# A change to a kernel

A Trainium2 kernel in raw Bass. Each change is traced through the code before it is run; then its result is given, and at the end why.

## The inputs

From the reference program:

~~~python
D_MODEL = 1024
BATCH = 1
SEQ = 1024
DEPTH = 1
GRID_W = 64
EPS = 1e-6
SSD_HEADS = 16
SSD_HEADDIM = 64
D_SSD = SSD_HEADS * SSD_HEADDIM
SSD_GROUPS = 4
SSD_HPG = SSD_HEADS // SSD_GROUPS
SSD_STATE = 128
SSD_CHUNK = 128
CONV_W = 5
D_XBC = D_SSD + 2 * SSD_GROUPS * SSD_STATE
NA_HEADS = 16
NA_HEADDIM = 64
D_NA = NA_HEADS * NA_HEADDIM
NA_KH = 8
NA_KW = 16
NA_QB = 16
NA_KB = NA_QB + NA_KW
PEER_HEADS = 8
PEER_NKEYS = 128
PEER_EXPERTS = PEER_NKEYS * PEER_NKEYS
PEER_TOPK = 16
PEER_DKEY = 256
PEER_DHALF = PEER_DKEY // 2
PEER_CHUNK = 128
IN_SIZES = (D_SSD, D_XBC, SSD_HEADS, SSD_HEADS, 3 * D_NA, D_MODEL, D_MODEL)
D_IN = sum(IN_SIZES)
IN_OFFSETS = [int(o) for o in np.cumsum(IN_SIZES)[:-1]]
kernel_name = "hybrid_ssd_natten_peer_block"
_drawn_inputs = setup_inputs
def setup_inputs(seed: int = 0) -> dict:
    key = jax.random.key(seed)
    ks = jax.random.split(key, 32)
    f32 = jnp.float32
    nrm = lambda k, shape, s: jax.random.normal(k, shape, f32) * s
    dt0 = jnp.exp(jax.random.uniform(ks[8], (DEPTH, 2, SSD_HEADS), f32) * (np.log(0.1) - np.log(0.001)) + np.log(0.001))
    dt_bias = dt0 + jnp.log(-jnp.expm1(-dt0))
    a_log = jnp.log(jax.random.uniform(ks[9], (DEPTH, 2, SSD_HEADS), f32, 1.0, 16.0))
    return {
        "x": nrm(ks[0], (BATCH, SEQ, D_MODEL), 1.0),
        "c": nrm(ks[1], (BATCH, D_MODEL), 1.0),
        "w_ada": nrm(ks[2], (DEPTH, D_MODEL, 6 * D_MODEL), D_MODEL ** -0.5),
        "b_ada": nrm(ks[3], (DEPTH, 6 * D_MODEL), 0.01),
        "norm1_g": 1.0 + nrm(ks[4], (DEPTH, D_MODEL), 0.05),
        "w_in": nrm(ks[5], (DEPTH, D_MODEL, D_IN), D_MODEL ** -0.5),
        "conv_w": nrm(ks[6], (DEPTH, CONV_W, D_XBC), CONV_W ** -0.5),
        "conv_b": nrm(ks[7], (DEPTH, D_XBC), 0.01),
        "dt_bias_f": dt_bias[:, 0],
        "dt_bias_b": dt_bias[:, 1],
        "a_log_f": a_log[:, 0],
        "a_log_b": a_log[:, 1],
        "d_skip": 1.0 + nrm(ks[10], (DEPTH, SSD_HEADS), 0.1),
        "ssd_norm_g": 1.0 + nrm(ks[11], (DEPTH, D_SSD), 0.05),
        "w_ssd_br": nrm(ks[12], (DEPTH, D_SSD, D_MODEL), D_SSD ** -0.5),
        "na_rpb": nrm(ks[13], (DEPTH, NA_HEADS, 2 * NA_KH - 1, 2 * NA_KW - 1), 0.1),
        "w_na_br": nrm(ks[14], (DEPTH, D_NA, D_MODEL), D_NA ** -0.5),
        "w_out": nrm(ks[15], (DEPTH, D_MODEL, D_MODEL), D_MODEL ** -0.5),
        "norm2_g": 1.0 + nrm(ks[16], (DEPTH, D_MODEL), 0.05),
        "peer_wq": nrm(ks[17], (DEPTH, D_MODEL, PEER_HEADS * PEER_DKEY), D_MODEL ** -0.5),
        "peer_keys": nrm(ks[18], (DEPTH, 2, PEER_NKEYS, PEER_DHALF), PEER_DHALF ** -0.5),
        "peer_u": nrm(ks[19], (DEPTH, PEER_EXPERTS, D_MODEL), D_MODEL ** -0.5),
        "peer_v": nrm(ks[20], (DEPTH, PEER_EXPERTS, D_MODEL), PEER_HEADS ** -0.5),
        "final_g": 1.0 + nrm(ks[21], (D_MODEL,), 0.05),
    }
def setup_inputs(seed=0):
    import zlib
    import numpy as np
    out = dict(_drawn_inputs(seed))
    spreads = {}
    factors = {'b_ada': 3.12, 'conv_b': 6.682, 'd_skip': 4.704, 'ssd_norm_g': 2.842, 'na_rpb': 4.343}
    for name, (base, spread) in spreads.items():
        noise = np.random.default_rng([zlib.crc32(name.encode()), seed]).standard_normal(out[name].shape)
        drawn = base * np.exp(spread * noise) if base else spread * noise
        out[name] = __import__('jax').numpy.asarray(drawn.astype(out[name].dtype))
    for name, factor in factors.items():
        out[name] = (out[name] * factor).astype(out[name].dtype)
    return out
~~~

## The kernel

This version passes the check below. Parts that the changes do not touch are left out, as marked.

~~~python
import numpy as np
import concourse.bass as bass
from concourse import mybir
from contextlib import ExitStack
P = 128
SEQ, DM = 1024, 1024
TT = SEQ // P
KD = DM // P
HALF = 512
GRID_W, GRID_H = 64, SEQ // 64
EPS = 1e-6
SSD_HEADS, HEADDIM, GROUPS, HPG, STATE = 16, 64, 4, 4, 128
# ... lines 13 to 27 left out
PEER_HEADS, NKEYS, TOPK, DHALF = 8, 128, 16, 128
# ... lines 29 to 32 left out
SOON = 2
def build_program(nc, a, out):
# ... lines 35 to 42 left out
    zg_scr = scratch("zg_scr", [3, SEQ, DM])
# ... lines 44 to 48 left out
    x_scr = scratch("x_scr", [SEQ, DM])
    state_scr = scratch("state_scr", [TT, 2, P, DM])
    bc_scr = scratch("bc_scr", [TT, 2, P, GROUPS * STATE])
    tab_scr = scratch("tab_scr", [TT, P, 6 * SSD_HEADS])
    mask_scr = scratch("mask_scr", [P, 4, P])
# ... lines 54 to 56 left out
    with top:
# ... lines 58 to 61 left out
        def banks(ctx, name, n):
            return ctx.enter_context(nc.psum_tensor(name, [P, n * HALF], f32))
        stored = nc.alloc_semaphore(name="out_stored")
        held = []
        def sem(name):
            held.append(nc.alloc_semaphore(name=name))
            return held[-1]
# ... lines 69 to 73 left out
        ident = sb("ident", [P, P])
        y_rstd = sb("y_rstd", [P, TT])
        mid = ExitStack()
        with mid:
# ... lines 78 to 84 left out
            BT = sbm("BT", [P, GROUPS, SEQ])
            CT = sbm("CT", [P, GROUPS, SEQ])
# ... lines 87 to 109 left out
def stage_condition(nc, a, opener, banks, sem, consts, xs, whole, CT, w_in, n1, cT, n1_scr, ahead):
    ALU, ACT = mybir.AluOpType, mybir.ActivationFunctionType
    ident, upto, since, after, before, ones = consts
    ROWS = 3 * KD
# ... lines 114 to 118 left out
        rows = sb("rowsA", [ROWS, P])
        cols = sb("colsA", [P, ROWS])
# ... lines 121 to 261 left out
def stage_project(nc, a, opener, banks, sem, w_in, ident, ones, n1, cT, X, BT, CT, dt, dA, mod_scr, rpb_scr, ahead):
# ... lines 263 to 265 left out
    RW, RS = 2, 2
# ... lines 267 to 513 left out
def stage_gates(nc, opener, banks, sem, w_in, n1, zg_scr, v_scr):
# ... lines 515 to 517 left out
    BLOCKS = [(3, i, COL_V + i * HALF, ACT.Copy, TT) for i in range(2)]
# ... lines 519 to 522 left out
    CB, KH = len(BLOCKS), KD // 2
    RP, RS = KD + KH, 4
# ... lines 525 to 611 left out
def stage_qk(nc, opener, banks, sem, w_in, n1, qk_scr, rpb_scr, rpm_scr):
    f32r = mybir.dt.float32r
    ALU, ACT = mybir.AluOpType, mybir.ActivationFunctionType
    BLOCKS = 2 * KD
# ... lines 616 to 710 left out
def stage_ssd(nc, a, opener, banks, sem, consts, X, BT, CT, dt, dA, zg_scr, y_rstd, y_scr, late_ssd):
    f32r = mybir.dt.float32r
    ALU, ACT = mybir.AluOpType, mybir.ActivationFunctionType
    ident, upto, since, after, before, ones = consts
    H, GP = SSD_HEADS, HPG * HEADDIM
    UNITS = SOON * GROUPS
    x_scr, state_scr, bc_scr, tab_scr, mask_scr = late_ssd
    TAB = TT * H
    ctx = ExitStack()
    with ctx:
        sb = opener(ctx)
        tabs = sb("tabs", [P, 6, TT, H])
# ... lines 723 to 726 left out
        d_skip = sb("d_skip", [P, H])
        xb_state = sb("xb_state", [P, 2, DM])
        tmp = sb("tmpD", [P, DM])
        x_dt = sb("x_dt", [P, 2, 2, DM])
# ... lines 731 to 736 left out
        E = sb("E", [P, 2, HPG, P])
        cb = sb("cb", [P, 2, P])
        M = sb("M", [P, 2, 2, HPG, P])
        off = sb("off", [P, 2, GP])
# ... lines 741 to 744 left out
        ps_a = [banks(ctx, f"ps_a{i}", 1) for i in range(2)]
        ps_cb = banks(ctx, "ps_cb", 1)
        ps_y = [banks(ctx, f"ps_y{i}", 1) for i in range(2)]
        ps_off = banks(ctx, "ps_off", 1)
        ps_st = banks(ctx, "ps_st", 2)
        s_skip, tab_mm, tab_exp, w_done = sem("d_skip"), sem("d_tabmm"), sem("d_tabexp"), sem("d_w")
# ... lines 751 to 754 left out
            sem("d_rhs"), sem("d_amm"), sem("d_e"), sem("d_cbmm"), sem("d_m"), sem("d_ymm"), sem("d_y"))
# ... lines 756 to 758 left out
        s_y, s_late = sem("d_ykept"), sem("d_late")
# ... lines 760 to 766 left out
        def heads(t):
            return t.rearrange("p (h e) -> p h e", e=HEADDIM)
        with nc.Block() as block:
# ... lines 770 to 880 left out
            def _(v):
# ... lines 882 to 910 left out
                for u in range(UNITS + 1):
# ... lines 912 to 925 left out
                    if u >= 1:
                        w = u - 1
                        c, g = divmod(w, GROUPS)
                        cols = slice(g * GP, (g + 1) * GP)
# ... lines 930 to 969 left out
            def _(pe):
# ... lines 971 to 1013 left out
                for u in range(UNITS):
# ... lines 1015 to 1022 left out
                    cols = slice(g * GP, (g + 1) * GP)
# ... lines 1024 to 1030 left out
                    for h in range(HPG):
                        hc = slice(g * GP + h * HEADDIM, g * GP + (h + 1) * HEADDIM)
# ... lines 1033 to 1041 left out
def stage_tail(nc, a, opener, banks, sem, ident, mod_scr, rpm_scr, n1_scr, qk_scr, zg_scr, v_scr, y_scr, h_scr, n2_scr, score_scr, w_in, y_rstd, late_ssd, out, s_out):
# ... lines 1043 to 1045 left out
    GRAIN_HEADS = 2
    GRAIN = GRAIN_HEADS * TOPK
# ... lines 1048 to 1050 left out
    QUADS = 4
    QUAD = P // QUADS
    BATCHES = GRAIN // QUADS
    RT, RW, RG, RS, RQ, SETS, MIX, RP = 2, 2, 2, 3, 2, 3, 2, 3
    LANE_BANKS = 3
    ctx = ExitStack()
    with ctx:
# ... lines 1058 to 1065 left out
        n2 = sb("n2", [P, DM])
# ... lines 1067 to 1102 left out
        gin = sb("gin", [P, RG, HALF])
        st = sb("st", [P, RS, HALF])
        prod = sb("prod", [P, HALF])
        qrow = sb("qrow", [P, RQ, HALF])
        qcol = sb("qcol", [P, RQ, 4, P])
# ... lines 1108 to 1115 left out
        ps_l = banks(ctx, "ps_l", LANE_BANKS)
        s_small, s_rows, s_end_rows = sem("t_small"), sem("t_rows"), sem("t_endrows")
        small_mm, small_ev, gain_done = sem("t_smallmm"), sem("t_smallev"), sem("t_gain")
        p_mm, p_act, p_dve = sem("p_mm"), sem("p_act"), sem("p_dve")
        s_w = [sem(f"p_w{r}") for r in range(RW)]
        s_tok = [sem(f"p_tok{r}") for r in range(RT)]
        s_gin = [sem(f"p_gin{r}") for r in range(RG)]
        s_gst = [sem(f"p_gst{r}") for r in range(RS)]
        s_in = [sem(f"p_in{r}") for r in range(SETS)]
        s_xin = [sem(f"p_x{r}") for r in range(MIX)]
        s_keep = [sem(f"p_keep{r}") for r in range(MIX)]
        s_n2 = [sem(f"p_n2{r}") for r in range(RT)]
        p_mean, p_root, p_norm, p_chain = sem("p_mean"), sem("p_root"), sem("p_norm"), sem("p_chain")
        s_pair = [sem(f"c_pair{r}") for r in range(RP)]
        zeroed, qk_done, s_read, max_done, exp_done_a, pt_mm, pt_ev, pv_done, o_done, rinv_done, diag_done = (
# ... lines 1131 to 1138 stand in the diff
        s_u = [sem(f"f_u{i}") for i in range(RU)]
        s_v = [sem(f"f_v{i}") for i in range(RV)]
        iota_done, zero_done, n2_held, topk_done = sem("f_iota"), sem("f_zero"), sem("f_n2held"), sem("f_topk")
        u_used, v_used, act_done, weight_done, shifted, exp_done = (
# ... lines 1143 to 1148 left out
        PASSES = tuple((t, t + 1) for t in range(0, TT, 2))
        ROWS = [tuple(range(2 * p[0], 2 * p[-1] + 2)) for p in PASSES]
        KEY0 = [first_row[rows[0]] // 2 * 2 for rows in ROWS]
        KEYS = [-(-(first_row[rows[-1]] + NA_KH - k0) // 2) for rows, k0 in zip(ROWS, KEY0)]
        BIAS0 = [min(slot0[r] for r in rows) for rows in ROWS]
        BIASES = [max(slot0[r] for r in rows) + NA_KH - b0 for rows, b0 in zip(ROWS, BIAS0)]
        def buffers(a_pass):
# ... lines 1156 to 1158 left out
            for shape in ((RP, nk * P), (RP, nr, P), (RP, nk, P), (RP, BIASES[a_pass], GRID_W), (2, 4, P), (2, P)):
                n = 1
                for d in shape:
                    n *= d
                v = base[:, at:at + n]
                views.append(v.rearrange("p (a b) -> p a b", a=shape[0]) if len(shape) == 2 else
                             v.rearrange("p (a b c) -> p a b c", a=shape[0], b=shape[1]))
# ... lines 1166 to 1187 stand in the diff
            jobs += [("turn", "y", t, half) for t in tiles[1:] for half in range(2)]
            jobs += [("mul", "ssd", c, t) for c in range(2) for t in tiles]
            return jobs
        def prepare(tiles):
            jobs = [("turn", "mix", t, half) for t in tiles for half in range(2)]
            jobs += [("mul", "out", c, t) for c in range(2) for t in tiles]
            jobs += [("norm1", t) for t in tiles]
            for t in tiles:
                jobs += [("norm2", t), ("turn", "n2", t, 0), ("turn", "n2", t, 1)]
            order = [(b, t) for b in range(QW // HALF) for t in tiles]
            for i in range(len(order) + 2):
                if i < len(order):
                    jobs.append(("mul", "q", *order[i]))
                if 1 <= i <= len(order):
                    jobs.append(("turnq", *order[i - 1]))
                if i >= 2:
                    jobs.append(("score", *order[i - 2]))
            return jobs
# ... lines 1206 to 1219 stand in the diff
        FIRST2 = first.index(("score", 0, 0)) + 1
        PASS_END = [len(first)]
        JOBS = first
        for p in range(1, len(PASSES)):
            late = [t for t in PASSES[p] if t >= EARLY]
            recurrence, attention = recur(PASSES[p]), attend(p)
            JOBS = JOBS + (gate(late) if late else []) + recurrence[:-3] + attention[:1] + recurrence[-3:] + attention[1:] + merge(PASSES[p]) + prepare(PASSES[p])
            PASS_END.append(len(JOBS))
        ALL_UNITS = [PAIRS * len(rows) for rows in ROWS]
        UNITS_BEFORE = [sum(ALL_UNITS[:p]) for p in range(len(PASSES))]
        OPEN_AT = [JOBS.index(("open", p)) for p in range(len(PASSES))]
        CLOSE_AT = [JOBS.index(("att", p, ALL_UNITS[p] + 3)) for p in range(len(PASSES))]
        PSUM_KINDS = ("turn", "mul", "turnq", "score")
        number, evac_at, evac_of, bank_of = {}, {}, [], {}
        block_of, block_last, blocks = {}, [], []
        set_of, set_last, set_ready, set_jobs = {}, [], [], []
        tok_of, tok_last, tok_kind = {}, [], []
        gin_of, gin_jobs, st_of, st_jobs, q_of = {}, [], {}, [], {}
# ... lines 1238 to 1314 left out
        def stored_wait(engine, k):
            engine.wait_ge(s_gst[k % RS], 16 * (k // RS + 1))
        def tok_loads(g):
            return sum(1 for i in range(g + 1) if i % RT == g % RT and tok_kind[i][0] == "y")
        def tok_norms(g):
            return sum(1 for i in range(g + 1) if i % RT == g % RT and tok_kind[i][0] == "n2")
# ... lines 1321 to 1329 left out
        last_before = [max([number[n] for n in number if n < at], default=None) for at in OPEN_AT]
        def passes_between(n, later):
            return [p for p in range(1, len(PASSES)) if n < OPEN_AT[p] < later]
        def load_block(sp, blk):
            first = [n for n in block_of if block_of[n] == blk][0]
# ... lines 1335 to 1349 left out
        def load_gin(sp, g):
            if g >= RG:
                sp.wait_ge(p_dve, evac_at[gin_jobs[g - RG]][1])
            what, c, t = JOBS[gin_jobs[g]][1:]
            sp.dma_start(gin[:, g % RG, :], zg_scr[1 if what == "ssd" else 2, t * P:(t + 1) * P, c * HALF:(c + 1) * HALF]).then_inc(s_gin[g % RG], 16)
        def load_n1(sp, n):
            f = set_of[n]
            t = JOBS[n][1]
            if f >= SETS:
                sp.wait_ge(p_mm, number[set_last[f - SETS]] + 1)
            cols = slice((t - EARLY) * P, (t - EARLY + 1) * P)
            sp.dma_start(inT[:, f % SETS, :, :], n1_scr[:, cols].rearrange("(k p) n -> p k n", p=P)).then_inc(s_in[f % SETS], 16)
        def pair_loads(a_pass, p):
            return a_pass * len(range(p % RP, PAIRS, RP)) + p // RP + 1
        def load_pair(sp, a_pass, p):
            kT, qd, V, bias, PT, diag = ATT[a_pass]
            rows, nk, done = ROWS[a_pass], KEYS[a_pass], s_pair[p % RP]
            k0 = KEY0[a_pass] * GRID_W
            cols = slice(p * P, (p + 1) * P)
            for hh in range(2):
                part = slice(hh * HEADDIM, (hh + 1) * HEADDIM)
                src = qk_scr[p * P + hh * HEADDIM:p * P + (hh + 1) * HEADDIM, rows[0] * GRID_W:(rows[-1] + 1) * GRID_W]
                sp.dma_start(qd[part, p % RP, :, hh * GRID_W:(hh + 1) * GRID_W], src.rearrange("d (r q) -> d r q", q=GRID_W)).then_inc(done, 16)
            sp.dma_start(kT[:, p % RP, :], qk_scr[DM + p * P:DM + (p + 1) * P, k0:k0 + nk * P]).then_inc(done, 16)
            sp.dma_start(V[:, p % RP, :, :], v_scr[p, :, KEY0[a_pass] // 2:KEY0[a_pass] // 2 + nk, :]).then_inc(done, 16)
            sp.dma_start(bias[:, p % RP, :, :], rpm_scr[p, :, :].rearrange("q (s k) -> q s k", s=SLOTS)[:, BIAS0[a_pass]:BIAS0[a_pass] + BIASES[a_pass], :]).then_inc(done, 16)
        def sp_start_att(sp, a_pass):
            if a_pass:
                sp.wait_ge(p_mm, last_before[a_pass] + 1)
# ... lines 1379 to 1401 stand in the diff
            kind = JOBS[n][0]
            if kind == "att":
                a_pass, it = JOBS[n][1:]
                nr = len(ROWS[a_pass])
# ... lines 1406 to 1409 left out
                if it == ALL_UNITS[a_pass] + 3:
                    if a_pass:
# ... lines 1412 to 1414 left out
                        for g in [g for g in range(len(gin_jobs)) if gin_jobs[g] > n][:RG]:
                            load_gin(sp, g)
            if kind == "open":
# ... lines 1418 to 1423 stand in the diff
                blk = block_of[n]
                if n == block_last[blk] and blk + RW < len(blocks):
                    first = min(k for k in block_of if block_of[k] == blk + RW)
                    if not passes_between(n, first):
                        load_block(sp, blk + RW)
                if n in gin_of and gin_of[n] + RG < len(gin_jobs):
                    g = gin_of[n] + RG
                    if not passes_between(n, gin_jobs[g]):
                        load_gin(sp, g)
            if kind == "turn" and JOBS[n][1] == "mix" and JOBS[n][3] == 1:
                t = JOBS[n][2]
                sp.wait_ge(p_mm, number[n] + 1)
                sp.dma_start(mix[:, t % MIX, :], a["x"][0, t * P:(t + 1) * P, :]).then_inc(s_xin[t % MIX], 16)
            if kind == "norm2":
                t = JOBS[n][1]
                rows = slice(t * P, (t + 1) * P)
                sp.wait_ge(p_norm, norm_no[t] + 1)
                sp.dma_start(h_scr[rows, :], mix[:, t % MIX, :]).then_inc(s_keep[t % MIX], 16)
                g = tok_of[n]
                sp.dma_start(n2_scr[rows, :], tok[:, g % RT, :]).then_inc(s_n2[g % RT], 16)
            if n in st_of:
                k = st_of[n]
                sp.wait_ge(p_act, evac_at[n][1])
                if kind == "score":
                    b, t = JOBS[n][1:]
                    sp.dma_start(score_scr[t * P:(t + 1) * P, b * HALF:(b + 1) * HALF], st[:, k % RS, :]).then_inc(s_gst[k % RS], 16)
# ... lines 1450 to 1458 left out
        def pe_job(pe, n, part):
# ... lines 1460 to 1474 left out
            if kind == "turn":
                what, t, half = JOBS[n][1:]
                if what == "mix":
                    pe.wait_ge(p_dve, evac_at[mix_job[half, t]][1])
                    src = mix[:, t % MIX, :]
                else:
                    g = tok_of[n]
                    src = tok[:, g % RT, :]
# ... lines 1483 to 1492 left out
            elif kind == "mul":
# ... lines 1494 to 1505 left out
                if part == 3:
                    last.then_inc(p_mm, 1)
            elif kind == "turnq":
                b, t = JOBS[n][1:]
                i = q_order.index(q_of[b, t])
                pe.wait_ge(p_act, evac_at[q_of[b, t]][1])
                for k in range(4):
                    last = nc.tensor.transpose(bank[:, k * P:(k + 1) * P], qrow[:, i % RQ, k * P:(k + 1) * P], ident[:, :])
                last.then_inc(p_mm, 1)
            elif kind == "score":
                b, t = JOBS[n][1:]
                i = q_order.index(q_of[b, t])
                pe.wait_ge(p_act, evac_at[q_turned[i]][1])
                for k in range(4):
                    last = nc.tensor.matmul(bank[:, k * P:(k + 1) * P], qcol[:, i % RQ, k, :], keysT[:, k % 2, :], start=True, stop=True)
                last.then_inc(p_mm, 1)
# ... lines 1522 to 1526 left out
            return ps_n[:, 0:P] if a_pass == 0 and u % 2 else ps_l[:, HALF:HALF + P]
        def turned_bank(a_pass, u):
            return acc[:, HALF:] if a_pass == 0 and u % 2 else ps_l[:, 2 * HALF:3 * HALF]
# ... lines 1530 to 1583 stand in the diff
                y = tok[:, tok_of[turn_at(t, "y", 0)] % RT, :]
                act.wait_ge(p_mm, last_before[t // 2] + 1)
                nc.scalar.activation(qrow[:, :, :].rearrange("p r n -> p (r n)"), y, ACT.Square, accum_out=ystat[:, k % 2:k % 2 + 1]).then_inc(d_sq, 1)
            elif kind == "sroot":
                act.wait_ge(d_mean, k + 1)
# ... lines 1589 to 1631 stand in the diff
                s = ystat[:, k % 2:k % 2 + 1]
                nc.vector.tensor_scalar(s, s, 1.0 / DM, EPS, ALU.mult, ALU.add).then_inc(d_mean, 1)
# ... lines 1634 to 1640 stand in the diff
            rows, g0, units = ROWS[a_pass], UNITS_BEFORE[a_pass], ALL_UNITS[a_pass]
            nr, nk = len(rows), KEYS[a_pass]
            held = 2 if a_pass == 0 else 1
            if part == 0 and it < units:
                u = it
                p, i = divmod(u, nr)
                if u == 0:
                    pe.wait_ge(zeroed, a_pass + 1)
                    if a_pass:
                        for b in range(LANE_BANKS):
                            evac_wait(pe, last_before[a_pass] - b)
# ... lines 1652 to 1689 left out
        def act_attend(act, n):
            a_pass, it = JOBS[n][1:]
            kT, qd, V, bias, PT, diag = ATT[a_pass]
            g0, units = UNITS_BEFORE[a_pass], ALL_UNITS[a_pass]
# ... lines 1694 to 1717 left out
        def act_job(act, n):
# ... lines 1719 to 1734 left out
            if kind == "turn":
# ... lines 1736 to 1739 left out
                if what == "y":
                    for k in range(4):
                        last = nc.scalar.activation(inT[:, f % SETS, 4 * half + k, :], bank[:, k * P:(k + 1) * P], ACT.Copy,
                                                    scale=g_cols[:, 4 * half + k:4 * half + k + 1])
# ... lines 1744 to 1767 left out
        def dve_attend(v, n):
            a_pass, it = JOBS[n][1:]
            kT, qd, V, bias, PT, diag = ATT[a_pass]
            rows, g0, units = ROWS[a_pass], UNITS_BEFORE[a_pass], ALL_UNITS[a_pass]
# ... lines 1772 to 1794 left out
        def dve_link(v, ins):
            dve_links[0] += 1
            ins.then_inc(p_chain, 1)
            v.wait_ge(p_chain, dve_links[0])
# ... lines 1799 to 1858 left out
        with nc.Block() as block:
# ... lines 1860 to 1883 left out
            def _(act):
                act.wait_ge(small_mm, 1)
                nc.scalar.activation(keysT[:, :, :], ps_turn[:, 0:2 * P].rearrange("p (z n) -> p z n", z=2), ACT.Copy)
                nc.scalar.activation(g_cols[:, :], ps_turn[:, 2 * P:2 * P + KD], ACT.Copy).then_inc(small_ev, 1)
# ... lines 1888 to 1891 left out
            def _(v):
                v.wait_ge(iota_done, 1)
                nc.vector.tensor_copy(iota16[:, :], iota_i[:, :])
                for n in range(FIRST2):
                    dve_job(v, n)
                    if n == CLOSE_AT[0]:
                        v.wait_ge(s_rows, 64)
                        nc.vector.scalar_tensor_tensor(out=gain2[:, :], in0=gain2[:, :], scalar=1.0, in1=qs[:, 0:DM], op0=ALU.add, op1=ALU.mult).then_inc(gain_done, 1)
            @block.tensor
            def _(pe):
                pe.wait_ge(s_small, 32)
                for z in range(2):
                    nc.tensor.transpose(ps_turn[:, z * P:(z + 1) * P], qs[:, DM + (z + 1) * P:DM + (z + 2) * P], ident[:, :])
                nc.tensor.transpose(ps_turn[:, 2 * P:2 * P + KD], qs[0:KD, DM:DM + P], ident[0:KD, 0:KD]).then_inc(small_mm, 1)
# ... lines 1906 to 1908 left out
                        pe_job(pe, n, part)
        GELU_AT, WEIGHT_AT, TURN_W_AT, SPREAD_AT = 0, 3, 4, 6
        TURN_I_AT, IDXT_AT = 14, 20
# ... lines 1912 to 1921 stand in the diff
        part_slot, job_slot = {}, {}
        begin, start = FIRST2, 0
        for p, end in enumerate(PASS_END):
            stop = p * len(PASSES[0]) * PICKS - PASS_MARGIN if p else FIRST_END
            gap, seen, cost = {}, set(), 0.0
# ... lines 1927 to 1933 stand in the diff
                cost += PE_COST.get(kind, 0.0) * pe_parts(n)
            scale = (stop - start - sum(gap.values())) / cost
            at = float(start)
            slot = start
            for n in range(begin, end):
                kind = JOBS[n][0]
                at += gap.get(n, 0)
                for part in range(pe_parts(n)):
                    part_slot[n, part] = int(at)
# ... lines 1943 to 1952 stand in the diff
            begin, start = end, stop
        pe_at, job_at = {}, {}
        for key in part_slot:
            pe_at.setdefault(part_slot[key], []).append(key)
        for n in job_slot:
            job_at.setdefault(job_slot[n], []).append(n)
# ... lines 1959 to 1988 left out
        with nc.Block() as block:
            @block.sync
            def _(sp):
                def load_scores(t, g):
                    cols = slice(g * HALF, (g + 1) * HALF)
# ... lines 1994 to 2024 left out
            def _(pool):
                for i in range(TT + 1):
                    for j in slots(i):
                        n = i * PICKS + j
                        m, k = fetched(n)
                        if m is not None:
# ... lines 2031 to 2035 left out
                            col = k % QUADS * BATCHES + k // QUADS
# ... lines 2037 to 2046 left out
            def _(act):
                for i in PHASES:
                    for j in slots(i):
# ... lines 2050 to 2066 left out
                        if m is not None:
# ... lines 2068 to 2072 left out
                            for r in range(TOGETHER):
                                rows = slice(r * GRAIN, (r + 1) * GRAIN)
                                dst = spread[rows, m % 2, QUAD:].rearrange("p (s c) -> p s c", c=QUAD)[:, :, r:r + 1]
                                nc.scalar.activation(dst, ps_turn[rows, GRAIN:2 * GRAIN].unsqueeze(2), ACT.Copy).then_inc(spread_done, 1)
# ... lines 2077 to 2082 left out
            def _(v):
# ... lines 2084 to 2094 left out
                def route(t, g, part):
                    if part < 2 * GRAIN_HEADS:
                        if part == 0:
                            if t:
                                v.wait_ge(s_qs[g], 16 * t)
                            else:
                                v.wait_ge(p_act, evac_at[JOBS.index(("score", g, 0))][1])
                        b = 2 * GRAIN_HEADS * g + part
# ... lines 2103 to 2124 stand in the diff
                    if t >= RI:
                        v.wait_ge(turned_i, GRAINS * (t - RI) + g + 1)
                    link(nc.vector.scalar_tensor_tensor(out=idx_f[:, t % RI, picks].rearrange("p (h k) -> p h k", k=TOPK), in0=e_f[:, :, 0, :],
                                                        scalar=float(NKEYS), in1=e_f[:, :, 1, :], op0=ALU.mult, op1=ALU.add))
                    if t >= RI:
                        v.wait_ge(u_used, (t - RI) * PICKS + (g + 1) * GRAIN)
                    nc.vector.tensor_copy(idx[:, t % RI, picks], idx_f[:, t % RI, picks]).then_inc(topk_done, 1)
                    if t >= 2:
                        v.wait_ge(weight_done, GRAINS * (t - 2) + g + 1)
                    nc.vector.tensor_tensor(gates[:, t % 2, heads, :], top[:, :, :], top[:, :, 0:1].broadcast_to([P, GRAIN_HEADS, TOPK]),
                                            ALU.subtract).then_inc(shifted, 1)
                    v.wait_ge(shifted, GRAINS * t + g + 1)
                def weigh(m):
                    t, g = divmod(m, GRAINS)
                    heads = slice(g * GRAIN_HEADS, (g + 1) * GRAIN_HEADS)
                    v.wait_ge(exp_done, (m + 1) * GRAIN_HEADS)
# ... lines 2141 to 2144 left out
                    for e in range(GRAIN_HEADS):
                        hd = g * GRAIN_HEADS + e
                        picks = slice(hd * TOPK, (hd + 1) * TOPK)
                        ins = nc.vector.scalar_tensor_tensor(out=weight[:, picks], in0=dots[:, picks], scalar=grec[:, e:e + 1],
# ... lines 2149 to 2200 left out
            def _(pe):
                def turn(src, c0, done):
# ... lines 2203 to 2217 left out
                def add_experts(m, b):
# ... lines 2219 to 2226 left out
                    for half in range(2):
                        cols = slice(half * HALF, (half + 1) * HALF)
# ... lines 2229 to 2264 left out
~~~

## The check

Each version is built for the chip and then run in the instruction-level simulator with its race detector on. The run must end, and the outputs must be finite and agree with the reference within bounds. A version can fail by a data race, a semaphore race, a deadlock, NaN or inf, wrong values, a read of memory that it has not written, or a refusal by the build. The simulator fills memory that was never written with NaN and refuses most reads of bytes that still belong to an earlier tile.

## Change 1, to the kernel above

~~~diff
--- before.py
+++ after.py
@@ -1131,8 +1131,10 @@
             sem("c_zeroed"), sem("c_qk"), sem("c_sread"), sem("c_max"), sem("c_exp"), sem("c_ptmm"), sem("c_ptev"), sem("c_pv"), sem("c_o"),
             sem("c_rinv"), sem("c_diag"))
         half_done = sem("c_half")
-        s_late, d_rhs, d_dec, d_e, d_m, d_off, d_offr, d_y, d_yr, d_gated, d_sq, d_mean, d_root, d_rstd = (
-            sem("e_late"), sem("e_rhs"), sem("e_dec"), sem("e_e"), sem("e_m"), sem("e_off"), sem("e_offr"), sem("e_y"), sem("e_yr"),
+        s_lead, s_core, s_zin = [sem("e_lead0"), sem("e_lead1")], [sem("e_core0"), sem("e_core1")], sem("e_zin")
+        d_scaled, d_cb = sem("e_scaled"), sem("e_cb")
+        d_rhs, d_dec, d_e, d_m, d_off, d_offr, d_y, d_yr, d_gated, d_sq, d_mean, d_root, d_rstd = (
+            sem("e_rhs"), sem("e_dec"), sem("e_e"), sem("e_m"), sem("e_off"), sem("e_offr"), sem("e_y"), sem("e_yr"),
             sem("e_gated"), sem("e_sq"), sem("e_mean"), sem("e_root"), sem("e_rstd"))
         s_qs = [sem(f"f_qs{g}") for g in range(GRAINS)]
         s_n2in, s_back = sem("f_n2in"), sem("f_back")
@@ -1166,22 +1168,24 @@
                 at += n
             return views
         ATT = [buffers(p) for p in range(len(PASSES))]
+        SH, GP = SSD_HEADS, HPG * HEADDIM
         def late_buffers():
             at, views = 0, []
-            for n in (DM, DM, 2 * DM, 2 * GROUPS * STATE, 4 * P, P, 2 * DM, 2 * HPG * P, HPG * P, 2 * HPG * P, 2 * HPG * HEADDIM, 2 * P):
+            for n in (DM, DM, 2 * DM, 2 * GROUPS * STATE, 4 * P, 2 * P, 4 * DM, 2 * HPG * P, 2 * HPG * P, 2 * HPG * P, 2 * P):
                 views.append(lane[:, at:at + n])
                 at += n
             return views
-        x_late, z_late, state_late, bc_late, masks, tab, x_dt, rhs, E, M, off, cb = late_buffers()
-        bc_late = bc_late.rearrange("p (i n) -> p i n", i=2)
-        state_late = state_late.rearrange("p (d n) -> p d n", d=2)
+        x_late, z_late, state_first, bc_first, masks, tabs, x_dt, rhs, E, M, cb = late_buffers()
+        bc_late = [bc_first.rearrange("p (i n) -> p i n", i=2), qcol[:, :, :, :].rearrange("p r k n -> p r (k n)")]
+        state_late = [[state_first[:, 0:DM], state_first[:, DM:]], [gin[:, :, :].rearrange("p r n -> p (r n)"), st[:, 0:2, :].rearrange("p r n -> p (r n)")]]
         masks = masks.rearrange("p (i n) -> p i n", i=4)
-        x_dt = x_dt.rearrange("p (d n) -> p d n", d=2)
+        tabs = tabs.rearrange("p (i n) -> p i n", i=2)
+        x_dt = x_dt.rearrange("p (i d n) -> p i d n", i=2, d=2)
         rhs = rhs.rearrange("p (d h n) -> p d h n", d=2, h=HPG)
+        E = E.rearrange("p (i n) -> p i n", i=2)
         M4 = M.rearrange("p (d h n) -> p d h n", d=2, h=HPG)
+        off = prod
         x_scr, state_scr, bc_scr, tab_scr, mask_scr = late_ssd
-        SH, GP = SSD_HEADS, HPG * HEADDIM
-        LATE_LOADS = 9
         def merge(tiles):
             jobs = [("turn", "y", tiles[0], half) for half in range(2)]
             jobs += [("mul", "na", c, t) for c in range(2) for t in tiles]
@@ -1206,14 +1210,23 @@
         def gate(tiles):
             return [("load", t) for t in tiles] + [("mul", "gate", c, t) for c in (4, 5, 0, 1, 2, 3) for t in tiles]
         def recur(tiles):
-            jobs = []
-            for i, t in enumerate(tiles):
-                ends = [("smean", tiles[i - 1]), ("sroot", tiles[i - 1]), ("srstd", tiles[i - 1])] if i else []
-                jobs += [("sload", t)] + ends + [("sprep", t)]
-                for g in range(GROUPS):
-                    jobs += [("sdec", t, g), ("soff", t, g), ("sy", t, g)]
-                jobs.append(("send", t))
-            return jobs + [("smean", tiles[-1]), ("sroot", tiles[-1]), ("srstd", tiles[-1])]
+            first, second = tiles
+            units = [(t, g) for t in tiles for g in range(GROUPS)]
+            jobs = [("sload", first), ("srhs", first)] + [("sx", first, i) for i in range(3)] + [("sdec", *units[0]), ("sload", second)]
+            for k, (t, g) in enumerate(units):
+                jobs.append(("soff", t, g))
+                if k + 1 < len(units):
+                    jobs.append(("sdec", *units[k + 1]))
+                jobs.append(("sy", t, g))
+                if t == first and g >= 1:
+                    jobs.append(("sx", second, g - 1))
+                if t == second and g == 0:
+                    jobs += [("smean", first), ("sroot", first), ("srstd", first)]
+                if g == GROUPS - 1:
+                    jobs.append(("send", t))
+                    if t == first:
+                        jobs.append(("sz", second))
+            return jobs + [("smean", second), ("sroot", second), ("srstd", second)]
         def attend(a_pass):
             return [("open", a_pass)] + [("att", a_pass, it) for it in range(PAIRS * len(ROWS[a_pass]) + 4)]
         first = attend(0) + merge(PASSES[0]) + prepare(PASSES[0])
@@ -1379,23 +1392,38 @@
                 sp.wait_ge(d_gated, 2 * a_pass)
             for p in range(RP):
                 load_pair(sp, a_pass, p)
-        def load_late(sp, t):
-            k = t - SOON
-            if t == PASSES[t // 2][0]:
-                sp.wait_ge(p_mm, last_before[t // 2] + 1)
-                for i in range(MIX):
-                    sp.wait_ge(s_keep[i], 16 * (t // 2))
-            else:
-                sp.wait_ge(d_gated, k)
+        def load_z(sp, t):
             for c in (4, 5) if t >= EARLY else ():
                 stored_wait(sp, st_of[JOBS.index(("mul", "gate", c, t))])
-            rows = slice(t * P, (t + 1) * P)
-            for dst, src in ((tab[:, 0:6 * SH], tab_scr[t, :, :]), (tab[:, 6 * SH:7 * SH], a["d_skip"][0].partition_broadcast(P)), (masks, mask_scr),
-                             (x_late, x_scr[rows, :]), (bc_late[:, 0, :], bc_scr[t, 0, :, :]), (bc_late[:, 1, :], bc_scr[t, 1, :, :]),
-                             (state_late[:, 0, :], state_scr[t, 0, :, :]), (state_late[:, 1, :], state_scr[t, 1, :, :]), (z_late, zg_scr[0, rows, :])):
-                sp.dma_start(dst, src).then_inc(s_late, 16)
-        def late_loaded(engine, t):
-            engine.wait_ge(s_late, 16 * LATE_LOADS * (t - SOON + 1))
+            sp.dma_start(z_late, zg_scr[0, t * P:(t + 1) * P, :]).then_inc(s_zin, 16)
+        def load_late(sp, t):
+            i, rows = t % 2, slice(t * P, (t + 1) * P)
+            lead, core = s_lead[i], s_core[i]
+            if i == 0:
+                sp.wait_ge(p_mm, last_before[t // 2] + 1)
+                for b in range(MIX):
+                    sp.wait_ge(s_keep[b], 16 * (t // 2))
+                sp.dma_start(masks, mask_scr).then_inc(lead, 16)
+            else:
+                sp.wait_ge(d_scaled, 3 * (t - SOON))
+            sp.dma_start(tabs[:, i, 0:6 * SH], tab_scr[t, :, :]).then_inc(lead, 16)
+            sp.dma_start(tabs[:, i, 6 * SH:7 * SH], a["d_skip"][0].partition_broadcast(P)).then_inc(lead, 16)
+            sp.dma_start(x_late, x_scr[rows, :]).then_inc(lead, 16)
+            if i:
+                n = JOBS.index(("sload", t))
+                for k in [k for k, m in enumerate(st_jobs) if m < n][-RS:]:
+                    stored_wait(sp, k)
+                sp.wait_ge(p_dve, evac_at[[m for m in gin_jobs if m < n][-1]][1])
+            for k in range(2):
+                sp.dma_start(bc_late[i][:, k, :], bc_scr[t, k, :, :]).then_inc(core, 16)
+            for d in range(2):
+                sp.dma_start(state_late[i][d], state_scr[t, d, :, :]).then_inc(core, 16)
+            if i == 0:
+                load_z(sp, t)
+        def lead_loaded(engine, t):
+            engine.wait_ge(s_lead[t % 2], 16 * (4 - t % 2) * (t // 2))
+        def core_loaded(engine, t):
+            engine.wait_ge(s_core[t % 2], 16 * 4 * (t // 2))
         def job_pass(n):
             return JOBS[n][1]
         def sp_job(sp, n):
@@ -1418,6 +1446,9 @@
                 sp_start_att(sp, job_pass(n))
             if kind == "sload":
                 load_late(sp, JOBS[n][1])
+            if kind == "sz":
+                sp.wait_ge(d_gated, JOBS[n][1] - SOON)
+                load_z(sp, JOBS[n][1])
             if kind == "load":
                 load_n1(sp, n)
             if kind == "mul":
@@ -1530,54 +1561,64 @@
         ps_a, ps_off, ps_cb, ps_y = ps_l[:, 0:HALF], ps_l[:, HALF:2 * HALF], ps_l[:, 2 * HALF:2 * HALF + P], ps_l[:, 2 * HALF + P:2 * HALF + P + GP]
         def pe_recur(pe, kind, t, g):
             u = (t - SOON) * GROUPS + g
-            rows = slice(g * STATE, (g + 1) * STATE)
+            i, rows = t % 2, slice(g * STATE, (g + 1) * STATE)
             if kind == "sdec":
-                if g == 0 and t == PASSES[t // 2][0]:
+                if g == 0 and i == 0:
                     for b in range(LANE_BANKS):
                         evac_wait(pe, last_before[t // 2] - b)
                 if g == 0:
-                    late_loaded(pe, t)
+                    lead_loaded(pe, t)
+                    core_loaded(pe, t)
                 pe.wait_ge(d_rhs, u + 1)
                 if u:
                     pe.wait_ge(d_e, u)
-                    pe.wait_ge(d_yr, u)
+                    pe.wait_ge(d_cb, u)
+                if u >= 2:
+                    pe.wait_ge(d_yr, u - 1)
                 for d in range(2):
                     nc.tensor.matmul(ps_a, masks[:, 2 + d, :], rhs[:, d, :, :].rearrange("p h n -> p (h n)"), start=(d == 0), stop=(d == 1))
-                nc.tensor.matmul(ps_cb, bc_late[:, 0, rows], bc_late[:, 1, rows], start=True, stop=True).then_inc(d_dec, 1)
+                nc.tensor.matmul(ps_cb, bc_late[i][:, 0, rows], bc_late[i][:, 1, rows], start=True, stop=True).then_inc(d_dec, 1)
             elif kind == "soff":
                 if u:
                     pe.wait_ge(d_offr, u)
                 for d in range(2):
-                    last = nc.tensor.matmul(ps_off[:, d * GP:(d + 1) * GP], bc_late[:, 1, rows], state_late[:, d, g * GP:(g + 1) * GP], start=True, stop=True)
+                    last = nc.tensor.matmul(ps_off[:, d * GP:(d + 1) * GP], bc_late[i][:, 1, rows], state_late[i][d][:, g * GP:(g + 1) * GP], start=True, stop=True)
                 last.then_inc(d_off, 1)
             else:
+                if u:
+                    pe.wait_ge(d_yr, u)
+                pe.wait_ge(d_offr, u + 1)
+                for d in range(2):
+                    nc.tensor.matmul(ps_y, ident[:, :], off[:, d * GP:(d + 1) * GP], start=(d == 0), stop=False)
                 pe.wait_ge(d_m, u + 1)
                 for h in range(HPG):
                     hc = slice(g * GP + h * HEADDIM, g * GP + (h + 1) * HEADDIM)
                     for d in range(2):
-                        last = nc.tensor.matmul(ps_y[:, h * HEADDIM:(h + 1) * HEADDIM], M4[:, d, h, :], x_dt[:, d, hc], start=(d == 0), stop=(d == 1))
+                        last = nc.tensor.matmul(ps_y[:, h * HEADDIM:(h + 1) * HEADDIM], M4[:, d, h, :], x_dt[:, i, d, hc], start=False,
+                                                stop=(d == 1 and h == HPG - 1))
                 last.then_inc(d_y, 1)
         def act_recur(act, kind, t, g):
             k = t - SOON
             u = k * GROUPS + g
             def build_rhs(unit):
+                tile, gu = SOON + unit // GROUPS, unit % GROUPS
+                if gu == 0:
+                    lead_loaded(act, tile)
                 if unit:
                     act.wait_ge(d_dec, unit)
-                gu = unit % GROUPS
                 for d in range(2):
                     for h in range(HPG):
                         col = 4 * SH + d * SH + gu * HPG + h
-                        last = nc.scalar.activation(rhs[:, d, h, :], masks[:, d, :], ACT.Copy, scale=tab[:, col:col + 1])
+                        last = nc.scalar.activation(rhs[:, d, h, :], masks[:, d, :], ACT.Copy, scale=tabs[:, tile % 2, col:col + 1])
                 last.then_inc(d_rhs, 1)
-            if kind == "sprep":
-                late_loaded(act, t)
+            if kind == "srhs":
                 build_rhs(u)
             elif kind == "sdec":
                 act.wait_ge(d_dec, u + 1)
-                if u:
-                    act.wait_ge(d_m, u)
-                nc.scalar.activation(E[:, :], ps_a, ACT.Exp).then_inc(d_e, 1)
-                if g + 1 < GROUPS:
+                if u >= 2:
+                    act.wait_ge(d_m, u - 1)
+                nc.scalar.activation(E[:, u % 2, :], ps_a, ACT.Exp).then_inc(d_e, 1)
+                if (u + 1) % (2 * GROUPS):
                     build_rhs(u + 1)
             elif kind == "send":
                 act.wait_ge(d_gated, k + 1)
@@ -1589,43 +1630,44 @@
                 s = ystat[:, k % 2:k % 2 + 1]
                 nc.scalar.activation(s, s, ACT.Sqrt).then_inc(d_root, 1)
         def dve_recur(v, kind, t, g):
-            k = t - SOON
+            k, i = t - SOON, t % 2
             u = k * GROUPS + g
             n_tok = tok_of[turn_at(t, "y", 0)]
             y = tok[:, n_tok % RT, :]
             cols = slice(g * GP, (g + 1) * GP)
             def heads(x):
                 return x.rearrange("p (h e) -> p h e", e=HEADDIM)
-            if kind == "sprep":
-                late_loaded(v, t)
-                for d in range(2):
-                    nc.vector.tensor_tensor(heads(x_dt[:, d, :]), heads(x_late), tab[:, (2 + d) * SH:(3 + d) * SH].unsqueeze(2).broadcast_to([P, SH, HEADDIM]),
-                                            ALU.mult)
-                v.wait_ge(p_mm, number[tok_last[n_tok - RT]] + 1)
-                if tok_kind[n_tok - RT][0] == "n2":
-                    v.wait_ge(s_n2[n_tok % RT], 16 * tok_norms(n_tok - RT))
-                dve_link(v, nc.vector.tensor_tensor(heads(y), heads(x_late), tab[:, 6 * SH:7 * SH].unsqueeze(2).broadcast_to([P, SH, HEADDIM]), ALU.mult))
+            if kind == "sx":
+                lead_loaded(v, t)
+                if g < 2:
+                    nc.vector.tensor_tensor(heads(x_dt[:, i, g, :]), heads(x_late), tabs[:, i, (2 + g) * SH:(3 + g) * SH].unsqueeze(2).broadcast_to([P, SH, HEADDIM]),
+                                            ALU.mult).then_inc(d_scaled, 1)
+                else:
+                    v.wait_ge(p_mm, number[tok_last[n_tok - RT]] + 1)
+                    if tok_kind[n_tok - RT][0] == "n2":
+                        v.wait_ge(s_n2[n_tok % RT], 16 * tok_norms(n_tok - RT))
+                    nc.vector.tensor_tensor(heads(y), heads(x_late), tabs[:, i, 6 * SH:7 * SH].unsqueeze(2).broadcast_to([P, SH, HEADDIM]),
+                                            ALU.mult).then_inc(d_scaled, 1)
             elif kind == "sdec":
                 v.wait_ge(d_dec, u + 1)
-                dve_link(v, nc.vector.tensor_tensor(cb.rearrange("p (d n) -> p d n", d=2), ps_cb.unsqueeze(1).broadcast_to([P, 2, P]), masks[:, 0:2, :], ALU.mult))
+                nc.vector.tensor_tensor(cb.rearrange("p (d n) -> p d n", d=2), ps_cb.unsqueeze(1).broadcast_to([P, 2, P]), masks[:, 0:2, :], ALU.mult).then_inc(d_cb, 1)
+            elif kind == "soff":
+                v.wait_ge(d_off, u + 1)
+                decay = tabs[:, i, 0:2 * SH].rearrange("p (d h) -> p d h", d=2)[:, :, g * HPG:(g + 1) * HPG].unsqueeze(3).broadcast_to([P, 2, HPG, HEADDIM])
+                by_side = lambda x: x.rearrange("p (d h e) -> p d h e", d=2, e=HEADDIM)
+                nc.vector.tensor_tensor(by_side(off[:, :]), by_side(ps_off), decay, ALU.mult).then_inc(d_offr, 1)
+                v.wait_ge(d_cb, u + 1)
                 v.wait_ge(d_e, u + 1)
                 shape = [P, 2, HPG, P]
-                nc.vector.tensor_tensor(M4, E.rearrange("p (h n) -> p h n", h=HPG).unsqueeze(1).broadcast_to(shape),
+                nc.vector.tensor_tensor(M4, E[:, u % 2, :].rearrange("p (h n) -> p h n", h=HPG).unsqueeze(1).broadcast_to(shape),
                                         cb.rearrange("p (d n) -> p d n", d=2).unsqueeze(2).broadcast_to(shape), ALU.mult).then_inc(d_m, 1)
-            elif kind == "soff":
-                v.wait_ge(d_off, u + 1)
-                for d in range(2):
-                    decay = tab[:, d * SH + g * HPG:d * SH + (g + 1) * HPG].unsqueeze(2).broadcast_to([P, HPG, HEADDIM])
-                    last = nc.vector.tensor_tensor(heads(off[:, d * GP:(d + 1) * GP]), heads(ps_off[:, d * GP:(d + 1) * GP]), decay, ALU.mult)
-                last.then_inc(d_offr, 1)
-                v.wait_ge(d_offr, u + 1)
-                dve_link(v, nc.vector.tensor_tensor(off[:, 0:GP], off[:, 0:GP], off[:, GP:], ALU.add))
-                dve_link(v, nc.vector.tensor_tensor(y[:, cols], y[:, cols], off[:, 0:GP], ALU.add))
             elif kind == "sy":
                 v.wait_ge(d_y, u + 1)
+                v.wait_ge(d_scaled, 3 * (k + 1))
                 nc.vector.tensor_tensor(y[:, cols], y[:, cols], ps_y, ALU.add).then_inc(d_yr, 1)
             elif kind == "send":
                 v.wait_ge(d_yr, (k + 1) * GROUPS)
+                v.wait_ge(s_zin, 16 * (k + 1))
                 nc.vector.tensor_tensor(y, y, z_late, ALU.mult).then_inc(d_gated, 1)
             elif kind == "smean":
                 v.wait_ge(d_sq, k + 1)
@@ -1634,7 +1676,7 @@
             elif kind == "srstd":
                 v.wait_ge(d_root, k + 1)
                 nc.vector.reciprocal(y_rstd[:, t:t + 1], ystat[:, k % 2:k % 2 + 1]).then_inc(d_rstd, 1)
-        RECUR = ("sload", "sprep", "sdec", "soff", "sy", "send", "smean", "sroot", "srstd")
+        RECUR = ("sload", "srhs", "sx", "sz", "sdec", "soff", "sy", "send", "smean", "sroot", "srstd")
         def pe_attend(pe, n, part):
             a_pass, it = JOBS[n][1:]
             kT, qd, V, bias, PT, diag = ATT[a_pass]
@@ -1912,10 +1954,10 @@
         FETCH_AT, SUM_AT = 13, 16
         FIN_SLOT = SUM_AT + GRAIN - QUADS + 2
         N2_SLOT, BACK_SLOT, OUT_SLOT = 104, 10, FIN_SLOT + 8
-        ROUTE_PARTS = 2 * GRAIN_HEADS + GRAIN_HEADS + 1
+        ROUTE_PARTS = 2 * GRAIN_HEADS + GRAIN_HEADS + 2
         ROUTE_LEAD, ROUTE_STEP, SCORES_LEAD = 36, 4, 76
         PHASES = range(-1, TT + 1)
-        PE_COST = dict(mul=0.66, turn=0.5, turnq=0.4, score=0.45, att=0.58, sdec=1.5, soff=1.2, sy=0.7)
+        PE_COST = dict(mul=0.66, turn=0.5, turnq=0.4, score=0.45, att=0.58, sdec=1.7, soff=1.5, sy=1.3)
         FIRST_END, PASS_MARGIN = 30, 12
         LATE_SLOTS = 8
         GAP = dict(gate=10, sdec=LATE_SLOTS + 3, att=11, y=3, na=4, ssd=3, mix=2, n2=8, q=1)
@@ -1927,7 +1969,7 @@
             for n in range(begin, end):
                 kind = JOBS[n][0]
                 name = kind if kind in ("att", "sdec") else JOBS[n][1] if kind in ("mul", "turn") else None
-                key = (name, JOBS[n][1]) if name == "sdec" else name
+                key = name
                 if p and name in GAP and key not in seen:
                     seen.add(key)
                     gap[n] = GAP[name]
@@ -1943,10 +1985,10 @@
                     at += PE_COST[kind] * scale
                 if kind == "att":
                     slot = max(slot, part_slot[n, 1])
-                elif kind in ("norm2", "smean", "sroot", "srstd"):
+                elif kind in ("norm2", "sx", "smean", "sroot", "srstd"):
                     slot += 1
-                elif kind == "sprep":
-                    slot = job_slot[JOBS.index(("sload", JOBS[n][1]))] + LATE_SLOTS
+                elif kind == "srhs":
+                    slot += LATE_SLOTS
                 elif pe_parts(n):
                     slot = max(slot, part_slot[n, pe_parts(n) - 1] + 1)
                 job_slot[n] = slot
@@ -2103,22 +2145,26 @@
                         top16(qs[:, b * P:(b + 1) * P], rest[:, :], best[:, part // 2, part % 2, :], where[:, part // 2, part % 2, :])
                     elif part < 3 * GRAIN_HEADS:
                         best_pairs(part - 2 * GRAIN_HEADS)
+                    elif part < ROUTE_PARTS - 1:
+                        match_picks()
                     else:
                         experts(t, g)
                 def best_pairs(hd):
                     link(nc.vector.tensor_tensor(cand[:, :, :], best[:, hd, 0, :].unsqueeze(2).broadcast_to([P, TOPK, TOPK]),
                                                  best[:, hd, 1, :].unsqueeze(1).broadcast_to([P, TOPK, TOPK]), ALU.add))
                     top16(cand[:, :, :].rearrange("p a b -> p (a b)"), cand2[:, :], top[:, hd, :], pos[:, hd, :])
-                def experts(t, g):
+                def match_picks():
                     shape = [P, GRAIN_HEADS * 2, TOPK, TOPK]
-                    picks = slice(g * GRAIN, (g + 1) * GRAIN)
-                    heads = slice(g * GRAIN_HEADS, (g + 1) * GRAIN_HEADS)
                     nc.vector.tensor_copy(where_f[:, :, :, :], where[:, :, :, :])
                     nc.vector.tensor_scalar(pos2[:, :, 0, :], pos[:, :, :], 4, None, ALU.logical_shift_right)
                     link(nc.vector.tensor_scalar(pos2[:, :, 1, :], pos[:, :, :], TOPK - 1, None, ALU.bitwise_and))
                     link(nc.vector.tensor_copy(pos_f[:, :, :, :], pos2[:, :, :, :]))
                     link(nc.vector.tensor_tensor(hit[:, :, :, :], iota16[:, :].unsqueeze(1).unsqueeze(1).broadcast_to(shape),
                                                  pos_f[:, :, :, :].rearrange("p h z k -> p (h z) k").unsqueeze(3).broadcast_to(shape), ALU.is_equal))
+                def experts(t, g):
+                    shape = [P, GRAIN_HEADS * 2, TOPK, TOPK]
+                    picks = slice(g * GRAIN, (g + 1) * GRAIN)
+                    heads = slice(g * GRAIN_HEADS, (g + 1) * GRAIN_HEADS)
                     link(nc.vector.tensor_tensor(hit[:, :, :, :], hit[:, :, :, :],
                                                  where_f[:, :, :, :].rearrange("p h z k -> p (h z) k").unsqueeze(2).broadcast_to(shape), ALU.mult))
                     link(nc.vector.tensor_reduce(e_f[:, :, :, :].rearrange("p h z k -> p (h z) k"), hit[:, :, :, :], AX.X, ALU.add))
~~~

### Trace

1. The hunks in diff order:
   - Semaphores: `s_late` is split into `s_lead`, `s_core` and `s_zin`; `d_scaled` and `d_cb` are new.
   - `late_buffers`: two `tabs`, two `x_dt`, two `E`. The second tile's `bc_late` is in `qcol` and its state in `gin` and `st`; `off` becomes `prod`.
   - `recur`: soff(u), sdec(u+1), sy(u) are interleaved.
   - `load_late`, `load_z`, and an `sz` job in `sp_job`.
   - `pe_recur`: `off` is added through `ident` matmuls into `ps_y`. `act_recur` and `dve_recur` get new waits.
   - `RECUR`, `ROUTE_PARTS` (7 to 8), costs, gaps, slots, and `experts` split into `match_picks` and `experts`.

2. Buffer sizes.
   - The old lane views total 11136 columns and the new ones 13312. The declaration of `lane` is left out, so its limit cannot be formed.
   - Aliases: `qcol` is 2×4×128 = 1024, which is two rows of 512. `gin` is 2×512 and `st[:, 0:2]` is 2×512, each one side of 1024. `prod` is 512 = 2·GP. A `tabs` half is 128 and uses 112. All fit.

3. Load counts.
   - The even tile adds 4 to `s_lead[0]` (masks, tab, d_skip, x) and the odd tile adds 3 to `s_lead[1]`. `16 * (4 - t % 2) * (t // 2)` gives 64 for t=2, 48 for t=3 and 128 for t=4.
   - `s_core` gets 4 per tile, so 64 per pass.
   - `s_zin` gets one per tile. The `sz` load waits `d_gated >= t - SOON`, and DVE increments that only after its own `s_zin` wait, so two z loads never share the count in flight. Each wait is a full total, as the Trainium skill requires of DMA semaphores.

4. Is `x_late` overwritten too early? For t=3, SP waits `d_scaled >= 3`. DVE adds exactly three in the `sx` jobs of t=2, the last readers of `x_late`. `tabs` and `x_dt` have separate halves. Closed.

5. Are `gin`, `st` and `qcol` free for tile 3?
   - `qcol`'s last readers are score matmuls, and SP has waited `p_mm` past `last_before` on the first tile.
   - `st`: the last RS = 3 stores are awaited, covering all three slots, gate stores included.
   - `gin`: the last earlier reader's `p_dve` count is awaited, and `passes_between` keeps prefetches out until attention closes.
   - Reuse afterwards: ACT waits `d_gated` at `send` before writing `st` or `qcol` for later jobs. SP waits `d_gated >= 2 * a_pass` at the attention start before the later `load_gin`. Closed.

6. Deadlock on first, middle and last units.
   - u=0: ACT builds rhs 0; PE sdec 0 runs; ACT writes E and builds rhs 1; DVE writes cb; PE soff 0; DVE writes off and M; PE sdec 1 waits `d_rhs` 2, `d_e` 1, `d_cb` 1, all produced earlier.
   - u=3: ACT's sdec 3 builds rhs for unit 4 and waits tile 3's lead loads, which need only the three early `sx` jobs. The core loads need earlier evacuations. No cycle.
   - u=7: `(u + 1) % 8` is 0, so no rhs is built; the next pass's `srhs` builds unit 8 after `d_dec >= 8`.
   - The last three recurrence jobs are still smean, sroot, srstd, so the `[:-3]` split keeps its meaning.

7. SBUF rings.
   - E slot u%2: ACT waits `d_m >= u-1`, so M(u-2) has read it.
   - M and `off` at unit u are written in DVE's soff(u), behind its sy(u-1), which waited `d_y >= u`; PE has then read both.
   - `cb` is single: cb(u+1) comes after M(u) on the strict FIFO VectorE queue.
   - M waits `d_cb`; the y add waits `d_scaled` at 3(k+1). Reads after writes are covered.

8. PSUM accumulation. `ps_y` opens with `start=(d == 0)` on the first identity matmul over all 256 columns. The second identity and the eight head matmuls use `start=False`. `ps_cb` is in the same bank, and the opening matmul clears that bank's bits, but it leaves the data and `ps_cb`'s one-matmul group is finished. sdec(u+1)'s starting matmul comes before sy(u)'s opening one. The sums are right.

9. Bank 2 across engines. `ps_cb = ps_l[:, 2*HALF:2*HALF+P]` and `ps_y` follows it in one 2 KiB bank, on all 128 partitions. The Trainium skill (PSUM) says a TensorE write and a VectorE access to one bank and quadrant collide even at disjoint columns.
   - PE writes cb against DVE reading `ps_y`: sdec(U) waits `d_yr >= U-1`, so sy(U-2) has been read; within a pass sy(U-1) is issued later. Closed.
   - DVE reads `ps_cb` of unit u+1 against PE writing `ps_y` of unit u: PE order is soff(u), sdec(u+1), sy(u). PE's sy(u) waits `d_yr >= u`, `d_offr >= u+1`, `d_m >= u+1`. DVE order is soff(u) (offr, then M), sdec(u+1) (cb, giving `d_cb` u+2), sy(u). All three waits are met before the cb read.
   - With u=0: sy(0) needs `d_offr` 1 and `d_m` 1. After M(0), DVE goes on to `ps_cb` of unit 1 once `d_dec` is 2. PE has passed sdec(1) and may write `ps_y`. No wait names `d_cb >= 2`. Its only new PE use is at sdec(u) with `d_cb >= u`, one job too late.
   - In the old order M(u), which used cb(u), came before `d_m`, so sy(u) followed that read.
   - Middle, u=3: sy(3) against cb(4), the same. Last, u=7: no next sdec in the pass, so no exposure.
   - Could slot placement order them? `part_slot` and `job_slot` only set queue positions on separate engines. PE jobs in between may carry other waits in left-out lines; none printed is for `d_cb`.

10. Other banks. `ps_a` is in bank 0: PE rewrites it after `d_e`. `ps_off` is in bank 1: PE rewrites it after `d_offr`. Both closed.

11. Routing. 2·2 + 2 + 2 = 8 parts at step 4 occupy offsets 0 to 28 within a lead of 36, and a grain's 32 picks leave the next route starting after. `match_picks` ends with a linked write of `hit`, which `experts` reads. Single-buffered `where`, `pos` and `hit` stay on DVE in order. Closed as far as the printed lines go.

12. Weighing: loads, counts, rings and sums hold. The fault found is step 9: TensorE's `ps_y` write and VectorE's `ps_cb` read share a bank with nothing between them in seven of every eight units. The bytes are disjoint, so the failure depends on the bank conflict being reported; it is possible on the schedule rather than a certain wrong sum. The forecast is a PSUM bank conflict, with a pass as the main alternative.

Verdict before the run: it fails with a data race (chance of passing: 36 in 100).

### Result

The version failed with a data race.

~~~text
PsumBankConflict: PSUM bank conflict (core 0): DVE READ(ps_l) and the earlier PE WRITE(ps_l) both use PSUM bank 7, partitions 0-31, and nothing orders them: the earlier instruction is PE instruction #3419 and engine DVE is only synchronized with PE instructions through #3409.
Prior Instruction I-26418 :  PE Matmult out=[dt.float32@ps_l_set+1152:[[1536, 128], [1, 256]]] in=[dt.float32@prod_set+256:[[512, 128], [1, 256]], dt.float32@ident_set:[[128, 128], [1, 128]]] start_tensor_calc=False stop_tensor_calc=False tile_size=(128, 128) tile_position=(0, 0) 
Current Instruction I-18741 : DVE TensorTensor wait:S[e_dec]>=2 out=[dt.float32@lane_set+13056:[[13312, 128], [1, 256]]] in=[dt.float32@ps_l_set+1024:[[1536, 128], [0, 2], [1, 128]], dt.float32@lane_set+5120:[[13312, 128], [1, 256]]] op=AluOpType.mult  update:S[e_cb]++1
~~~

## Trying a fix

Step 9 found this at `u=0`: PE #3419 is the second identity matmul of `sy` 0, writing `ps_y` (`ps_l` +1152). The DVE read at +1024, waiting `e_dec` 2, is `ps_cb` of unit 1. DVE is synchronized only through #3409; PE needs that unit's `d_cb`.

~~~diff
--- before.py
+++ after.py
@@ -1589,4 +1589,5 @@
                     pe.wait_ge(d_yr, u)
                 pe.wait_ge(d_offr, u + 1)
+                pe.wait_ge(d_cb, min(u + 2, t // 2 * 2 * GROUPS))
                 for d in range(2):
                     nc.tensor.matmul(ps_y, ident[:, :], off[:, d * GP:(d + 1) * GP], start=(d == 0), stop=False)
~~~

The new wait puts each `ps_y` write behind the `ps_cb` read of the next unit. At a pass end the cap gives 8 or 16, already reached. PE issues sdec(u+1) before sy(u), and DVE reads `ps_cb` before its own sy(u), so the recurrence gains no cycle. No semaphore or space is added. Risks are interleaved routing work on the queues, likely harmless, and a later fault that this one hid. A pass is favoured. Chance of passing: 77 in 100.

The patched version failed with a data race.

~~~text
RaceCondition: Single-core race (core 0)
WRITE(lane) without proper synchronization with prior op READ(lane) which is DVE instruction #949, but this WRITE is only synchronized with DVE instructions through #947.
Prior Instruction I-18736 : DVE TensorTensor wait:S[e_e]>=1 out=[dt.float32@lane_set+12032:[[13312, 128], [1, 1024]]] in=[dt.float32@lane_set+11008:[[13312, 128], [0, 2], [1, 512]], dt.float32@lane_set+13056:[[13312, 128], [128, 2], [0, 4], [1, 128]]] op=AluOpType.mult  update:S[e_m]++1
Current Instruction I-18741 : DVE TensorTensor wait:S[e_dec]>=2 out=[dt.float32@lane_set+13056:[[13312, 128], [1, 256]]] in=[dt.float32@ps_l_set+1024:[[1536, 128], [0, 2], [1, 128]], dt.float32@lane_set+5120:[[13312, 128], [1, 256]]] op=AluOpType.mult  update:S[e_cb]++1
~~~

### A second try, on top of the first

The first cause was right: the bank conflict is gone, and a fault that it hid now shows. DVE #949 is M(0), with `e_m`, reading `cb` at `lane` +13056 under its `e_e` wait. The current instruction is sdec 1, waiting `e_dec` 2 and writing the same `cb`. Its PE dependency counts `d_cb` 1 and `d_offr` 1, both issued before M(0), so `d_dec` 2 does not cover #949; DVE is ordered only through #947. Step 7 relied on queue order here. The change set this off: sdec(u+1) now precedes sy(u), whose `d_y` wait follows PE's `d_m` wait, and the old `dve_link` calls are gone. The repair must make sdec(u) wait `d_m >= u` before the single `cb` is overwritten. `M4` and `off` are rewritten only after sy(u-1), so they need no addition.

~~~diff
--- before.py
+++ after.py
@@ -1652,4 +1652,6 @@
             elif kind == "sdec":
                 v.wait_ge(d_dec, u + 1)
+                if u:
+                    v.wait_ge(d_m, u)
                 nc.vector.tensor_tensor(cb.rearrange("p (d n) -> p d n", d=2), ps_cb.unsqueeze(1).broadcast_to([P, 2, P]), masks[:, 0:2, :], ALU.mult).then_inc(d_cb, 1)
             elif kind == "soff":
~~~

Waiting `d_m >= u` orders the overwrite of `cb` after M(u-1), the only reader of its previous contents. M(u-1) precedes sdec(u) on the same queue and needs nothing issued later, so no deadlock is added. `E`, `M4`, `off`, `x_dt` and `y` were recounted: each rewrite is ordered by a counted wait. What remains is a further hidden fault in the later passes, the borrowed `gin`, `st` and `qcol`, or the split routing. A pass is favoured. Chance of passing: 75 in 100.

The patched version passed the check.

The first run shows that `d_cb` removed the bank conflict, and the second that `d_m` removed the `cb` race; no run tested `d_m` alone, and the patched version was not run on a chip. It cures both reported faults: the `ps_y` matmuls of unit u no longer overlap the `ps_cb` read of unit u+1, and the job that makes that read waits for M(u), which is ahead of it on the same queue. For the `cb` rewrite only the check's report is shown, not harm on a chip. "8 or 16" omits 24, for tiles 6 and 7. "`d_offr` 1" is false: PE waits for it after sdec 1.

## Why change 1 failed

The Trainium skill's PSUM page decides the first fault: two engines on one bank and quadrant collide even at disjoint columns, giving status 1004 and mostly wrong reads. A chip would be harmed whenever the two accesses overlap in time (not run).

Before the change, sy(u) came before the next sdec. It waited `d_m`, which followed cb(u) on DVE, and the next sdec waited `d_yr`.

The second fault has another rule: in the check, queue order on VectorE does not by itself order a write after an earlier read of the same bytes; it takes a wait that counts that read or something behind it, or an explicit drain. Before the change, DVE's sy(u) waited `d_y` before the next cb, and PE had waited `d_m` by then.

The trace in hindsight. Step 9 decided the first fault. One detail of it is false: "one job too late". Where an sdec(u+2) follows in the pass, the first later wait that covers cb(u+1) is in that sdec(u+2), which is the second PE recurrence job after sy(u), behind soff(u+1).

The result settles step 12's doubt whether a conflict on disjoint columns is reported, and step 9's doubt whether a left-out wait ordered the pair. The lane total of step 2, 13312, agrees with the message.

Step 7's close on `cb` is false for this check: it rests on VectorE queue order, and the first try's run reported that rewrite as a race. So step 12's "rings" do not all hold. Step 11 rests partly on left-out scheduling lines, and for `where`, `pos` and `hit` on VectorE queue order, which in this check is not enough alone; the patched version passed with both unchanged.

To carry over. Where two engines use one PSUM bank and quadrant, check that a wait orders their accesses, even where the columns are disjoint; a change in the order of the jobs, as here, can take that order away. For this check, see too, where a buffer's last read and its rewrite are both on VectorE, that the rewrite comes after an explicit drain or after a wait that counts that read or a compute instruction behind it.
